# A change to a kernel

A Trainium2 kernel in Tile. Each change is traced through the code before it is run; then its result is given, and at the end why.

## The inputs

From the reference program:

~~~python
D_MODEL = 2048
BATCH = 1
SEQ = 256
DEPTH = 2
MEM_LEN = 256
EPS = 1e-6
ROPE_THETA = 10000.0
POOL_WINDOWS = (2, 4, 8, 16)
POOL_GROUPS = len(POOL_WINDOWS)
POOL_GC = D_MODEL // POOL_GROUPS
N_HEADS = 16
HEAD_DIM = D_MODEL // N_HEADS
IDX_HEADS = 16
IDX_DIM = 64
TOPK_MAX = 256
Q_BLOCK = 128
X_HEADS = 4
X_HEAD_DIM = 128
FFN_HIDDEN = ((8 * D_MODEL + 3 * 256 - 1) // (3 * 256)) * 256
ATTN_SPLITS = (N_HEADS * HEAD_DIM, HEAD_DIM, HEAD_DIM, IDX_HEADS * IDX_DIM, IDX_DIM, IDX_HEADS)
ATTN_IN = sum(ATTN_SPLITS)
N_POOL_LAYERS = (DEPTH + 1) // 2
N_ATTN_LAYERS = DEPTH // 2
HEAD_DIM_2 = 64
HALF_DIM = HEAD_DIM_2 // 2
N_MIXERS = 4
N_HEADS_PER_MIXER = 8
MIX_WIDTH = N_MIXERS * N_HEADS_PER_MIXER * HEAD_DIM_2
IN_COLS = 4 * MIX_WIDTH + N_HEADS_PER_MIXER
N_QK_NORMED = 3
RMS_EPS = 1e-6
DILATED_SEGMENTS = ((128, 1), (512, 4), (2048, 16))
MOBA_BLOCK = 256
MOBA_TOPK = 3
MOBA_Q_CHUNK = 64
NEG = -1e30
SCALE = HEAD_DIM_2 ** -0.5
_drawn_inputs = setup_inputs
def setup_inputs(seed=0):
    out = dict(first_inputs(seed))
    for name, value in second_inputs(seed + 1).items():
        if name != "x":
            out[name + "_2"] = value
    return out
def setup_inputs(seed=0):
    import zlib
    import numpy as np
    out = dict(_drawn_inputs(seed))
    spreads = {}
    factors = {'norm_xattn': 7.207,
     'norm_memory': 5.672,
     'norm_gain_2': 4.979,
     'q_norm_gain_2': 8.0,
     'k_norm_gain_2': 8.0}
    for name, (base, spread) in spreads.items():
        noise = np.random.default_rng([zlib.crc32(name.encode()), seed]).standard_normal(out[name].shape)
        drawn = base * np.exp(spread * noise) if base else spread * noise
        out[name] = jnp.asarray(drawn.astype(out[name].dtype))
    for name, factor in factors.items():
        out[name] = (out[name] * factor).astype(out[name].dtype)
    return out
~~~

## The kernel

This version passes the check below. Parts that the changes do not touch are left out, as marked.

~~~python
from contextlib import ExitStack
import numpy as np
import concourse.bacc as bacc
import concourse.bass as bass
import concourse.tile as tile
from concourse import mybir
from concourse.bass_utils import run_bass_kernel_spmd
F32 = mybir.dt.float32
F32R = mybir.dt.float32r
I32 = mybir.dt.int32
AF = mybir.ActivationFunctionType
OP = mybir.AluOpType
AX = mybir.AxisListType
S = 256
D = 2048
KC = 16
# ... lines 17 to 20 left out
RAW_BUFS, HL_BUFS = 4, 4
STAGES = ("pool", "x0", "f0", "dsa", "x1", "f1", "b0", "b1")
G_MIX, G_XA, G_FFN, G_MEM, G_FIN, G_2, G_PS = 0, 2, 4, 6, 7, 8, 10
C_ID, C_COLS, N_C1 = 0, 1, 2
C_CAUS, N_CD = 0, 3
# ... lines 26 to 28 left out
def _plan():
    p = []
    st = set(STAGES)
# ... lines 32 to 44 left out
    def ffn(i):
        h = 0
        for n in HB_PARTS:
            for j in range(h, h + n):
                p.append((("fg", i, j), 2048))
                p.append((("fu", i, j), 2048))
            for m in range(16):
                p.append((("fo", i, h, m), n * 128))
            h += n
    def dsa():
        p.append((("dki",), 1280))
        for j in range(8):
            p.append((("dqi", j), 2048))
        p.append((("dk",), 2048))
        p.append((("dv",), 2048))
        for j in range(16):
            p.append((("dq", j), 2048))
        for part in range(2):
            for j in range(8):
                p.append((("do", part, j), 2048))
    def blk(i):
        for j in range(16):
            p.append((("bg", i, j), 2048))
        p.append((("bf", i), 128))
        for m in (0, 2, 1, 3):
            for k in ("bq", "bk", "bv"):
                for j in range(4):
                    p.append(((k, i, m, j), 2048))
        for m in range(16):
            p.append((("bo", i, m), 12 * 128))
        for j in range(4):
            p.append((("bo2", i, j), 2048))
# ... lines 77 to 80 left out
    if "pool" in st:
        for g in range(4):
            p.append((("pw", g), 2048))
    if "x0" in st:
        xatt(0)
    if "f0" in st:
        ffn(0)
    if "dsa" in st:
        dsa()
    if "x1" in st:
        xatt(1)
    if "f1" in st:
        ffn(1)
    if "b0" in st:
        blk(0)
    if "b1" in st:
        blk(1)
    return p
class Net:
    def __init__(self, ctx, tc, A):
# ... lines 101 to 113 stand in the diff
            return A["w_" + k][key[1], key[2]]
        if k == "pw":
            return A["w_pw"][key[1]]
        if k == "fg":
            return A["w_fi"][key[1], key[2]]
        if k == "fu":
            return A["w_fi"][key[1], 44 + key[2]]
        if k == "fo":
            _, i, h, m = key
            n = dict(zip((0, 16, 32), HB_PARTS))[h]
            return A["w_fo"][i, m][:, h * 128:(h + n) * 128]
        if k in ("dki", "dk", "dv"):
            return A["w_" + k]
        if k in ("dqi", "dq"):
            return A["w_" + k][key[1]]
        if k == "do":
            return A["w_do"][key[1], key[2]]
        if k == "bg":
            return A["w_bg"][key[1], key[2]]
        if k == "bf":
            return A["w_bf"][key[1]]
        if k in ("bv", "bq", "bk"):
            return A["w_" + k][key[1], key[2], key[3]]
        if k == "bo":
            return A["w_bo"][key[1], key[2]]
        if k == "bo2":
            return A["w_bo2"][key[1], key[2]]
        raise KeyError(key)
    def _dma_to(self, n):
        while self.nd < min(n, len(self.plan)):
            key, o, f = self.plan[self.nd]
            t = self.wpool.tile([128, TF], F32, name="wraw", bufs=RAW_BUFS)
            self.nc.sync.dma_start(t[:, :f], self._wap(key)[:, o:o + f])
            self.raw[self.nd] = t
            self.nd += 1
# ... lines 149 to 170 stand in the diff
        return (*self.curt, o % tf)
    BUFS = {"t": 8, "fs2": 2, "P": 4, "PT": 3, "sq2": 4, "ny": 4, "rx": 4, "rot": 1, "QK": 3, "V2": 2}
    def tmp(self, tag="t", shape=(128, 256), dt=F32):
        pool = self.tpool if tag == "t" or shape[-1] <= 16 else self.ph
        return pool.tile(list(shape), dt, name=tag, tag=tag, bufs=self.BUFS.get(tag, 3))
    def hb(self, c, dt=F32R):
        return self.big.tile([128, 512], dt, name=f"hb{c}", tag=f"hb{c}", bufs=1)
    def ps(self, name):
        return self.psum.tile([128, 512], F32, name=name, tag=name, bufs={"mm": 3, "s": 2, "t": 2, "o": 1}[name])
    def ident(self, a=0, b=128):
        return self.cst[a:b, a:b]
    def tick(self):
        for g in list(self.gens):
            try:
                next(g)
            except StopIteration:
                self.gens.remove(g)
        if self.feed is not None:
            self.feed()
    def drain(self):
        while self.gens:
            self.tick()
# ... lines 193 to 198 stand in the diff
            hi, lo, o = self.w(key, off + i * 128)
            nc.tensor.matmul(ps, hi[:, o:o + 128], x, start=(i == 0), stop=False, skip_group_check=True)
            nc.tensor.matmul(ps[:, 256:512], lo[:, o:o + 128], x[:, 0:256], start=False,
# ... lines 202 to 207 stand in the diff
        for i, x in enumerate(xs):
            hi, lo, o = self.w(key, off + i * 128)
            p = ps[:, 0:256]
            nc.tensor.matmul(p, hi[:, o:o + 128], x[:, 0:256], start=(first and i == 0), stop=False)
            nc.tensor.matmul(p, hi[:, o:o + 128], x[:, 256:512], start=False, stop=False)
# ... lines 213 to 218 stand in the diff
            nc.tensor.matmul(ps[0:n, :], hi[:, o:o + n], x, start=(i == 0), stop=False, skip_group_check=True)
            nc.tensor.matmul(ps[0:n, 256:512], lo[:, o:o + n], x[:, 0:256], start=False,
# ... lines 221 to 226 stand in the diff
            wh, wl = hi[:, o:o + n], lo[:, o:o + n]
            for b in range(2):
                xh, xl = x[:, b * 128:b * 128 + 128], x[:, 256 + b * 128:256 + b * 128 + 128]
# ... lines 230 to 235 stand in the diff
        else:
            self.evq.append(fn)
            try:
                next(self.stat)
            except StopIteration:
                self.stat = None
# ... lines 242 to 244 left out
    def summed(self, ps, n=128):
        nc = self.nc
        b = self.tmp()
        nc.scalar.activation(b[0:n], ps[0:n, 256:512], AF.Copy)
        t = self.tmp()
        nc.vector.tensor_add(t[0:n], ps[0:n, 0:256], b[0:n])
        return t[0:n]
    def scaled(self, ps, R, out, n=128):
        self.nc.gpsimd.tensor_tensor(out, self.summed(ps, n), R[0:n], op=OP.mult)
    def unit(self, key, xs, fn):
        ps = self.mm_t(key, 0, xs)
        self.after(lambda: fn(ps))
# ... lines 257 to 269 stand in the diff
        if fast:
            nc.scalar.activation(q, src, AF.Square)
        else:
            nc.gpsimd.tensor_tensor(q, src, src, op=OP.mult)
        if not first:
            nc.gpsimd.tensor_tensor(acc, acc, q, op=OP.add)
    def rsqrt(self, y, v, n):
        nc = self.nc
        h = self.tmp("rsh", (128, n))
        i = self.tmp("rsi", (128, n), I32)
        t = self.tmp("rst", (128, n))
        nc.vector.tensor_scalar(h, v, -0.5, None, op0=OP.mult)
        nc.vector.tensor_scalar(i, v.bitcast(I32), 1, None, op0=OP.arith_shift_right)
        nc.vector.tensor_scalar(y.bitcast(I32), i, -1.0, float(0x5F3759DF), op0=OP.mult, op1=OP.add)
        for _ in range(4):
            nc.vector.tensor_mul(t, y, y)
            nc.vector.tensor_mul(t, t, h)
            nc.vector.scalar_tensor_tensor(y, t, 1.5, y, op0=OP.add, op1=OP.mult)
# ... lines 288 to 293 left out
    def bcast(self, out, r):
# ... lines 295 to 299 left out
        nc.scalar.activation(out, p[:, 0:256], AF.Copy)
    def norm_gen(self, acc, Rn, Rb):
        p = self.rowsum(acc)
        v = self.tmp("rsv", (128, 2))
        self.nc.vector.tensor_scalar(v, p, 1.0 / D, EPS, op0=OP.mult, op1=OP.add)
        self.rsqrt(Rn, v, 2)
        yield
        self.bcast(Rb, Rn)
    def norm2_gen(self, acc, acc2, Rn, Rb, X1b):
# ... lines 309 to 313 left out
        nc.vector.tensor_scalar(v, p, 1.0 / D, EPS, op0=OP.mult, op1=OP.add)
        self.rsqrt(r1, v, 2)
        p = self.rowsum(acc2)
# ... lines 317 to 319 left out
        nc.vector.tensor_scalar(v, v, 1.0, EPS, op0=OP.mult, op1=OP.add)
        self.rsqrt(r2, v, 2)
        nc.vector.tensor_mul(Rn, r1, r2)
        yield
        self.bcast(Rb, Rn)
        self.bcast(X1b, r1)
    def gain(self, n, c):
        return self.gains[:, n * 16 + c:n * 16 + c + 1]
    def prep(self, nxt, m, fast=False):
        if nxt is None:
            return
        x = self.XT[:, m, :]
        if nxt == "out":
            if m % 4 == 3:
# ... lines 334 to 344 stand in the diff
        self.sq_acc(self.acc, x, m == 0, fast and m % 2 == 1 or nxt == "stat")
    def new_norm(self):
# ... lines 347 to 352 stand in the diff
            self.stat = self.norm2_gen(self.acc, self.acc2, self.Rn, self.Rb, self.X1b)
        else:
            self.stat = self.norm_gen(self.acc, self.Rn, self.Rb)
    def resid(self, ps, m, nxt):
        nc = self.nc
# ... lines 358 to 360 left out
        self.prep(nxt, m)
    def resid_m(self, ps, m, nxt):
        x = self.XT[:, m, :]
        self.nc.vector.tensor_add(x, ps[:, 0:256], x)
        self.prep(nxt, m, True)
    QB = ((0, 128), (128, 384))
    def scores(self, fill, mask=None, maskr=None):
        nc = self.nc
        s = self.ps("s")
        P = self.tmp("P", (128, 384))
        fill(s)
        src = s
        if mask is not None:
            nc.vector.tensor_add(P, s[:, 0:384], mask)
            src = P
        nm = self.tmp("nm", (128, 2))
        sums = self.tmp("sums", (128, 2))
        for b, (lo, hi) in enumerate(self.QB):
            nc.vector.tensor_reduce(nm[:, b:b + 1], src[:, lo:hi], axis=AX.X, op=OP.max, negate=True)
            nc.scalar.activation(P[:, lo:hi], src[:, lo:hi], AF.Exp, bias=nm[:, b:b + 1], scale=1.0,
                                 accum_out=sums[:, b:b + 1])
        return P, sums
    def normed(self, ps):
        nc = self.nc
        P, sums = ps
        rec = self.tmp("rec", (128, 2))
        nc.vector.reciprocal(rec, sums)
        for b, (lo, hi) in enumerate(self.QB):
            nc.vector.tensor_scalar(P[:, lo:hi], P[:, lo:hi], rec[:, b:b + 1], None, op0=OP.mult)
        return P
    def turned(self, P):
        nc = self.nc
        pt = self.ps("t")
        for c in (0, 128, 256):
            nc.tensor.transpose(pt[:, c:c + 128], P[:, c:c + 128], self.ident())
        PT = self.tmp("PT", (128, 384))
        nc.scalar.activation(PT, pt[:, 0:384], AF.Copy)
        return PT
    def weighted(self, outs, Vs, PTs):
        nc = self.nc
        for o, V, PT in zip(outs, Vs, PTs):
            nc.tensor.matmul(o, V(0), PT[:, 0:256], start=True, stop=False, skip_group_check=True)
        for o, V, PT in zip(outs, Vs, PTs):
            nc.tensor.matmul(o[:, 128:256], V(1), PT[:, 256:384], start=False, stop=True, skip_group_check=True)
    def pair_gen(self, fills, Vs, outs, done, mask=None):
        a = self.scores(fills[0], mask)
        yield
        P0 = self.normed(a)
        a = self.scores(fills[1], mask)
        yield
        T0 = self.turned(P0)
        P1 = self.normed(a)
        yield
        T1 = self.turned(P1)
        yield
        o = outs()
        self.weighted(o, Vs, (T0, T1))
        done(o)
    def mem_prep(self, mload):
# ... lines 420 to 433 stand in the diff
        nc = self.nc
        KT = self.kvp[i].tile([128, 4, 256], F32, name=f"KT{i}")
        self.KT[i] = KT
        def ev(ps, j):
            nc.vector.scalar_tensor_tensor(KT[:, j, :], self.summed(ps), 128.0 ** -0.5, self.Mb, op0=OP.mult,
                                           op1=OP.mult)
        for j in range(4):
            self.unit(("xk", i, j), self.M, lambda ps, j=j: ev(ps, j))
    def kv_v(self, i, stat=None):
# ... lines 443 to 446 left out
        for j in range(4):
            self.mm_n(pp, ("xv", i, j), self.M[4 * j:4 * j + 4], 512, j == 0, j == 3)
            if stat is not None and j >= 2:
                next(stat, None)
            self.tick()
        for b in range(2):
            nc.vector.tensor_scalar(VN[:, b, :], pp[b], self.Mn[:, b:b + 1], None, op0=OP.mult)
    def pool_gen(self, pm):
# ... lines 455 to 462 stand in the diff
        yield
        for g in range(4):
            win = 2 << g
            for hf in range(2):
                c0 = 4 * g + 2 * hf
                h = cur = pm.tile([128, 2, 272], F32, name="pc", tag="pc", bufs=4)
                nc.vector.memset(cur[:, :, 0:16], 0.0)
                nc.gpsimd.tensor_tensor(cur[:, :, 16:272], self.XT[:, c0:c0 + 2, :],
                                        self.Rb[:, None, :].to_broadcast([128, 2, 256]), op=OP.mult)
# ... lines 472 to 476 left out
                while sh < win:
                    nx = pm.tile([128, 2, 272], F32, name="pc", tag="pc", bufs=4)
                    if 2 * sh < win:
                        nc.vector.memset(nx[:, :, 0:16], 0.0)
                    nc.vector.tensor_add(nx[:, :, 16:272], cur[:, :, 16:272], cur[:, :, 16 - sh:272 - sh])
                    cur = nx
                    sh *= 2
                d = pm.tile([128, 2, 256], F32, name="pd", tag="pd", bufs=1)
                nc.vector.tensor_mul(d, cur[:, :, 16:272], cnt[:, g:g + 1, :].to_broadcast([128, 2, 256]))
# ... lines 486 to 492 stand in the diff
            for c in range(4):
                m = 4 * g + c
                ps = self.mm_m(("pw", g), c * 512, self.X[4 * g:4 * g + 4])
                x = self.XT[:, m, :]
                self.nc.vector.scalar_tensor_tensor(x, ps[:, 0:256], self.gain(G_PS, m), x, op0=OP.mult,
                                                    op1=OP.add)
            for c in range(4):
                self.prep(nxt, 4 * g + c, True)
# ... lines 501 to 506 stand in the diff
                             start=True, stop=True)
        nm = self.tmp("nm", (128, 2))
        nc.vector.tensor_reduce(nm, s.rearrange("p (b k) -> p b k", b=2), axis=AX.X, op=OP.max, negate=True)
        P = self.tmp("P", (128, 512))
        sums = self.tmp("sums", (128, 2))
        for b in range(2):
            nc.scalar.activation(P[:, b * 256:b * 256 + 256], s[:, b * 256:b * 256 + 256], AF.Exp,
                                 bias=nm[:, b:b + 1], scale=1.0, accum_out=sums[:, b:b + 1])
        rec = self.tmp("rec", (128, 2))
        nc.vector.reciprocal(rec, sums)
        for b in range(2):
            nc.vector.tensor_scalar(P[:, b * 256:b * 256 + 256], P[:, b * 256:b * 256 + 256],
                                    rec[:, b:b + 1], None, op0=OP.mult)
        yield
        pt = self.ps("t")
        for b in range(2):
            for k in range(2):
                nc.tensor.transpose(pt[:, k * 256 + b * 128:k * 256 + b * 128 + 128],
                                    P[:, b * 256 + k * 128:b * 256 + k * 128 + 128], self.ident())
        PT = self.tmp("PT", (128, 512))
        nc.scalar.activation(PT, pt, AF.Copy)
        yield
        o = self.ps("o")[:, 0:256]
# ... lines 530 to 538 stand in the diff
            self.kv_k(i)
        self.O = [None] * 4
        self.softmax_tables()
# ... lines 542 to 555 stand in the diff
        h0 = 0
        for n in HB_PARTS:
            H = [None] * n
            for j in range(n):
                st = {}
                def ev_g(ps, st=st):
                    g = self.tmp()
                    nc.gpsimd.tensor_tensor(g, self.summed(ps), self.Rb, op=OP.mult)
                    sg = self.tmp()
                    nc.scalar.activation(sg, g, AF.Silu)
                    s2 = self.tmp("fs2")
                    nc.gpsimd.tensor_tensor(s2, sg, self.Rb, op=OP.mult)
                    st["s"] = s2
                def ev_u(ps, st=st, j=j, H=H):
                    h = self.tmp()
                    nc.vector.tensor_mul(h, self.summed(ps), st["s"])
                    H[j] = self.hb(j)
                    self.split(H[j], h)
# ... lines 574 to 587 stand in the diff
        parts, rest = [], two_pi
        for _ in range(3):
            q = 2.0 ** (7 - np.floor(np.log2(rest)))
            parts.append(float(np.floor(rest * q) / q))
            rest -= parts[-1]
        parts.append(float(np.float32(rest)))
        magic = 1.5 * 2 ** 23
        pi_below = float(np.nextafter(np.float32(np.pi), np.float32(0)))
        for name, col in (("a", 0), ("i", 1)):
            inv = self.cst[:, C_COLS * 128 + 2 * col:C_COLS * 128 + 2 * col + 1]
            sgn = self.cst[:, C_COLS * 128 + 2 * col + 1:C_COLS * 128 + 2 * col + 2]
            ang = self.tmp()
            nc.vector.tensor_scalar(ang, pf, inv, None, op0=OP.mult)
            k = self.tmp()
            nc.vector.tensor_scalar(k, ang, float(1.0 / two_pi), magic, op0=OP.mult, op1=OP.add)
# ... lines 603 to 610 stand in the diff
            nc.vector.tensor_scalar(sn, sn, sgn, None, op0=OP.mult)
            b = self.tmp()
            nc.vector.tensor_scalar(b, ang, -1.0, None, op0=OP.mult)
            nc.vector.tensor_tensor(b, b, ang, op=OP.min)
# ... lines 615 to 620 stand in the diff
            nc.sync.dma_start(rot[a:a + half], x[a + half:a + 2 * half])
            nc.sync.dma_start(rot[a + half:a + 2 * half], x[a:a + half])
        yield
        c = x.shape[1]
        cb, sb = (t[0:n, None, :].to_broadcast([n, c, 256]) for t in (cs, sn))
        nc.gpsimd.tensor_tensor(x, x, cb, op=OP.mult)
        nc.vector.tensor_tensor(rot, rot, sb, op=OP.mult)
        yield
        nc.vector.tensor_add(x, x, rot)
        if then:
            then()
    def dsa(self, nxt):
# ... lines 633 to 641 stand in the diff
        QI = dp.tile([128, 8, 256], F32, name="QI")
        WI = dp.tile([128, 2, 16], F32, name="WI")
        VT = dp.tile([128, 256], F32, name="VT")
        VA = dp.tile([128, 2, 128], F32, name="VA")
        MASK = dp.tile([128, 384], F32R, name="MASK")
        QA, O = [None] * 16, [None] * 16
        st = {"qi": 0}
        ready = []
        ps = self.mm_few(("dki",), 80)
        def ev_ki(ps):
            self.scaled(ps, self.Rb, KW[:, 0, :], 80)
# ... lines 653 to 655 left out
            def gen():
# ... lines 657 to 661 left out
                yield
                yield from self.rope_gen(KW[0:64, 0:1, :], KW[0:64, 1:2, :], 32, *self.ropes["i"], then, 64)
            self.gens.append(gen())
        self.after(lambda: ev_ki(ps))
        self.tick()
        def ev_qi(ps, j):
            self.scaled(ps, self.Rb, QI[:, j, :])
            if j % 4 == 3:
# ... lines 670 to 672 left out
                self.gens.append(self.rope_gen(QI[:, j - 3:j + 1, :], rot, 32, *self.ropes["i"], then))
        for j in range(8):
            self.unit(("dqi", j), self.X, lambda ps, j=j: ev_qi(ps, j))
            if j == 5:
                self.gens.append(self.index_gen(st, QI, KI, WI, MASK, cd))
        def ev_k(ps):
            self.scaled(ps, self.Rb, KA[:, 0, :])
            def then():
                nc.vector.tensor_scalar(KA[:, 0, :], KA[:, 0, :], 128.0 ** -0.5, None, op0=OP.mult)
            self.gens.append(self.rope_gen(KA[:, 0:1, :], KA[:, 1:2, :], 64, *self.ropes["a"], then))
        self.unit(("dk",), self.X, ev_k)
        def ev_v(ps):
            self.scaled(ps, self.Rb, VT)
# ... lines 686 to 692 left out
            self.gens.append(gen())
        self.unit(("dv",), self.X, ev_v)
        def heads_gen(h):
# ... lines 696 to 707 left out
            yield
            P = [self.normed(x) for x in a]
            yield
            T = [self.turned(x) for x in P]
            yield
# ... lines 713 to 715 left out
            for r in range(2):
                O[h + r] = self.hb(h + r)
                self.split(O[h + r], o[:, r * 256:r * 256 + 256])
        def feed():
            if st.get("mask") and ready and st["next"] + 1 in ready:
                self.gens.append(heads_gen(st["next"]))
# ... lines 722 to 724 left out
        def ev_q(ps, j):
            self.scaled(ps, self.Rb, QA[j][:, 0, :])
            self.gens.append(self.rope_gen(QA[j][:, 0:1, :], QA[j][:, 1:2, :], 64, *self.ropes["a"],
                                           lambda: ready.append(j)))
        for j in range(16):
            QA[j] = self.big.tile([128, 2, 256], F32, name=f"qa{j}", tag=f"hb{j}", bufs=1)
            self.unit(("dq", j), self.X, lambda ps, j=j: ev_q(ps, j))
            if j == 0:
                self.softmax_tables()
        while O[7] is None:
            self.tick()
        for part in range(2):
            if part:
# ... lines 738 to 743 stand in the diff
                    self.resid(ps, 2 * t + c, nxt if part else None)
                self.tick()
    def index_gen(self, st, QI, KI, WI, MASK, cd):
        nc = self.nc
        acc = self.ph.tile([128, 384], F32, name="iacc")
        nc.vector.tensor_copy(acc, cd)
        h = 0
        while h < 16:
            if st["qi"] * 8 <= h:
                yield
                continue
            rels = []
            for r in range(2):
# ... lines 757 to 761 left out
                rel = self.tmp("P", (128, 384))
                nc.scalar.activation(rel, s[:, 0:384], AF.Relu)
                rels.append(rel)
            yield
            for r in range(2):
                for b, (lo, hi) in enumerate(self.QB):
                    nc.vector.scalar_tensor_tensor(acc[:, lo:hi], rels[r][:, lo:hi], WI[:, b, h + r:h + r + 1],
                                                   acc[:, lo:hi], op0=OP.mult, op1=OP.add)
            h += 2
        for r in range(8):
            for b, (lo, hi) in enumerate(self.QB):
                m8 = self.tmp("m8", (128, 8))
                nc.vector.max(m8, acc[:, lo:hi])
                nc.vector.match_replace(acc[:, lo:hi], m8, acc[:, lo:hi], -3e38)
            if r % 3 == 2:
                yield
        nc.vector.tensor_scalar(acc, acc, -2e38, NEG, op0=OP.is_gt, op1=OP.mult)
        nc.vector.tensor_add(MASK, acc, cd)
        st["mask"] = True
    def hn_gen(self, x, gain, put):
# ... lines 782 to 784 left out
        yield
# ... lines 786 to 788 left out
        nc.scalar.activation(y, p, AF.Ln, scale=1.0 / 64, bias=self.eps)
        nc.scalar.activation(y, y, AF.Exp, scale=-0.5)
# ... lines 791 to 802 left out
        ps = self.mm_few(("bf", i), 8)
# ... lines 804 to 808 left out
        nc.scalar.activation(l, l, AF.Exp, scale=-1.0)
# ... lines 810 to 816 left out
    def block2(self, i, nxt):
        nc = self.nc
        bp = self.ph
        first = self.fin
# ... lines 821 to 872 left out
        for m in (0, 2, 1, 3):
# ... lines 874 to 879 left out
            def forget_rows(qk, T=T):
                t = T[qk] = bp.tile([128, 8, 256], F32, name=("QF", "KF")[qk], tag="QK", bufs=3)
                cum_b = self.cum[64:72, None, :].to_broadcast([8, 8, 256])
                lo, hi = ((64, 96), (96, 64))[qk]
# ... lines 884 to 889 left out
            def pairs_ready(m=m, T=T, V=V):
                for j in range(4):
                    pairs.append(lambda j=j: pair(m, j, T[0], T[1], V))
            def ev(ps, qk, j, m=m, T=T, left=left, roped=roped, V=V):
                if m == 1:
                    if qk == 0:
                        nc.vector.scalar_tensor_tensor(T[0][:, j, :], self.summed(ps), 0.125, self.Rb,
                                                       op0=OP.mult, op1=OP.mult)
                    else:
                        self.scaled(ps, self.Rb, T[1][:, j, :])
                    return
                x = rx[:, j, :] if m == 3 else T[qk][:, j, :]
                self.scaled(ps, self.Rb, x)
# ... lines 903 to 907 left out
                def put(gain, y):
                    if m == 3:
                        for r in range(2):
                            sl = slice(64 * r, 64 * r + 64)
                            nc.vector.scalar_tensor_tensor(T[qk][0:64, 2 * j + r, :], x[sl], gain[sl], y[sl],
                                                           op0=OP.mult, op1=OP.mult)
                    else:
                        nc.vector.scalar_tensor_tensor(x, x, gain, y, op0=OP.mult, op1=OP.mult)
                        left[qk] -= 1
                        if left[qk] == 0:
                            rot = self.tmp("rot", (128, 4, 256))
                            self.gens.append(self.rope_gen(T[qk], rot, 32, self.c2(C_COS, 2), self.c2(C_SIN, 2),
                                                           roped_one))
                self.gens.append(self.hn_gen(x, self.hg[:, g:g + 1], put))
            for qk in range(2):
                if m == 3:
                    forget_rows(qk)
                for j in range(4):
                    self.unit(("bq" if qk == 0 else "bk", i, m, j), self.X, lambda ps, qk=qk, j=j: ev(ps, qk, j))
            pp = [self.ps("mm"), self.ps("mm")]
            for j in range(4):
                self.mm_n(pp, ("bv", i, m, j), self.X[4 * j:4 * j + 4], 512, j == 0, j == 3)
                self.tick()
            nc.vector.tensor_scalar(V[:, 0, :], pp[0], self.Rn[:, 0:1], None, op0=OP.mult)
            nc.scalar.activation(V[:, 1, :], pp[1], AF.Copy, scale=self.Rn[:, 1:2])
            if m in (1, 3):
# ... lines 934 to 945 stand in the diff
        nc = self.nc
        zs, ls = [], []
        def score(r):
            q, k = qks[r]
            z = self.ps("st"[r])
# ... lines 951 to 956 left out
            a = self.tmp("P", (128, 384))
            nc.scalar.activation(a, z[:, 0:384], AF.Abs)
            nc.scalar.activation(a, a, AF.Exp, scale=-1.0)
            nc.scalar.activation(a, a, AF.Ln, bias=1.0)
            zs.append(z)
            ls.append(a)
        def logs(r):
            nc.vector.scalar_tensor_tensor(ls[r], zs[r][:, 0:384], 0.0, ls[r], op0=OP.max, op1=OP.add)
        def weights(r):
# ... lines 966 to 972 left out
            PT = self.tmp("PT", (128, 384))
            nc.scalar.activation(PT, z[:, 0:384], AF.Exp)
            return PT
        score(0)
        yield
        logs(0)
        score(1)
        yield
        T0 = weights(0)
        logs(1)
        yield
        T1 = weights(1)
        yield
# ... lines 986 to 988 left out
    def run(self):
        nc, tc, ctx, A = self.nc, self.tc, self.ctx, self.A
        st = STAGES
        ctx.enter_context(tc.manual_schedule())
        cp = ctx.enter_context(tc.tile_pool(name="const", bufs=1))
        self.stats = ctx.enter_context(tc.tile_pool(name="stats", bufs=1))
        self.tpool = ctx.enter_context(tc.tile_pool(name="tmp", bufs=2))
        self.psum = ctx.enter_context(tc.tile_pool(name="ps", bufs=1, space=bass.MemoryType.PSUM))
        self.wpool = ctx.enter_context(tc.tile_pool(name="w", bufs=1))
        self.big = big = ctx.enter_context(tc.tile_pool(name="big", bufs=1))
        self.XT = big.tile([128, KC, S], F32, name="XT")
        XOP = big.tile([128, KC, 512], F32R, name="XOP")
        self.X = [XOP[:, c, :] for c in range(KC)]
# ... lines 1002 to 1006 left out
        self.gfin2 = cp.tile([128, 16], F32, name="gfin2")
# ... lines 1008 to 1010 left out
        self.acc2 = cp.tile([128, 256], F32, name="acc2")
        nc.sync.dma_start(self.gains, A["gains"])
# ... lines 1013 to 1015 left out
        first = {"pool": "stat", "x0": G_XA, "f0": G_FFN, "dsa": G_MIX + 1, "x1": G_XA + 1, "f1": G_FFN + 1,
                 "b0": "fin", "b1": G_2 + 1}
        def begin():
            nc.sync.dma_start(self.cst, A["consts"])
            nc.sync.dma_start(self.hg, A["hgain"])
            nc.sync.dma_start(self.fbias, A["fbias"])
            nc.scalar.activation(self.identr, self.ident(), AF.Copy)
            nc.vector.tensor_scalar(self.hg[:, 0::2], self.hg[:, 0::2], 0.125, None, op0=OP.mult)
            nc.vector.tensor_mul(self.gfin2, self.gains[:, G_FIN * 16:G_FIN * 16 + 16],
# ... lines 1025 to 1032 stand in the diff
        def phase(name):
            return tc.tile_pool(name=name, bufs=1)
        with phase("b1") as self.b1:
            self.KT, self.VN = {}, {}
            with ExitStack() as c0:
                self.kvp = [c0.enter_context(phase("kv0")), self.b1]
                if "x0" in st or "x1" in st:
                    with phase("mload") as mload:
                        self.mem_prep(mload)
                begin()
                with phase("poolmix") as pm:
                    if "pool" in st:
                        self.gens.append(self.pool_gen(pm))
                    if "x0" in st:
                        self.kv_v(0, self.norm_gen(self.macc, self.Mn, self.Mb))
                        self.kv_k(0)
                        self.kv_k(1)
                    elif "x1" in st:
                        for _ in self.norm_gen(self.macc, self.Mn, self.Mb):
                            pass
                    self.drain()
                    if "pool" in st:
                        self.pool_mix(nxt("pool"))
# ... lines 1056 to 1067 stand in the diff
            if "f1" in st:
                with phase("ff1") as self.ph:
                    self.ffn(1, nxt("f1"))
        if "b0" in st or "b1" in st:
            with phase("b2") as self.ph:
                self.cst2 = self.ph.tile([128, N_C2 * 128], F32, name="cst2")
                nc.sync.dma_start(self.cst2, A["consts2"])
                self.stickr = self.ph.tile([128, 128], F32R, name="stickr")
                self.diagr = self.ph.tile([128, 128], F32R, name="diagr")
                m = self.tmp()
                nc.sync.dma_start(m, A["masks"])
                nc.scalar.activation(self.stickr, m[:, 0:128], AF.Copy)
                nc.scalar.activation(self.diagr, m[:, 128:256], AF.Copy)
                self.fin = "b0" in st
                if "b0" in st:
                    self.block2(0, nxt("b0"))
                if "b1" in st:
                    self.block2(1, nxt("b1"))
def _consts():
# ... lines 1087 to 1099 left out
    mult = ((dist >= 0) & (dist <= 128)) * 1 + ((dist >= 0) & (dist % 4 == 0)) + ((dist >= 0) & (dist % 16 == 0))
# ... lines 1101 to 1103 left out
    return {
        "consts": blocks(N_C1, a=(C_ID, np.eye(128)), b=(C_COLS, cols)),
        "constd": blocks(N_CD, a=(C_CAUS, caus), b=(C_CAUS + 2, caus)),
        "consts2": blocks(
# ... lines 1108 to 1110 left out
            g=(C_COS, np.cos(ang)), h=(C_SIN, np.sin(ang) * sgn[:, None])),
# ... lines 1112 to 1115 left out
def _cols(w, lo=0, hi=None):
# ... lines 1117 to 1170 left out
def _build(arrays):
    nc = bacc.Bacc("TRN2", target_bir_lowering=False, num_devices=1)
    A = {n: nc.dram_tensor(f"in_{n}_dram", v.shape, mybir.dt.from_np(v.dtype), kind="ExternalInput").ap()
         for n, v in arrays.items()}
    A["out"] = nc.dram_tensor("out_0_dram", (128, KC, S), F32, kind="ExternalOutput").ap()
# ... lines 1176 to 1186 left out
~~~

## The check

Each version is built for the chip and then run in the instruction-level simulator with its race detector on. The run must end, and the outputs must be finite and agree with the reference within bounds. A version can fail by a data race, a semaphore race, a deadlock, NaN or inf, wrong values, a read of memory that it has not written, or a refusal by the build. The simulator fills memory that was never written with NaN and refuses most reads of bytes that still belong to an earlier tile. Tile gives a tile its slot at its first write; tiles of one tag take their slots in the order in which the code first writes them, while other ready work may be reordered; a deadlock over slots is found when the kernel is built.

## Change 1, to the kernel above

~~~diff
--- before.py
+++ after.py
@@ -101,13 +101,14 @@
         self.tc, self.nc, self.A = tc, tc.nc, A
         self.ctx = ctx
         self.plan = [(key, o, min(_tf(key), f - o)) for key, f in _plan() for o in range(0, f, _tf(key))]
-        self.nd = self.ns = self.nx = 0
+        self.nd = self.ns = self.nl = self.nx = 0
         self.raw, self.hl = {}, {}
         self.cur = None
         self.gens = []
         self.evq = []
         self.stat = None
         self.feed = None
+        self.late = []
     def _wap(self, key):
         k, A = key[0], self.A
         if k in ("xk", "xv", "xq", "xo"):
@@ -149,22 +150,29 @@
     def _split_to(self, n):
         while self.ns < min(n, len(self.plan)):
             self._dma_to(self.ns + 1)
-            key, o, f = self.plan[self.ns]
+            f = self.plan[self.ns][2]
             t = self.raw.pop(self.ns)
             hi = self.wpool.tile([128, TF], F32R, name="whi", bufs=HL_BUFS)
+            self.nc.scalar.activation(hi[:, :f], t[:, :f], AF.Copy)
+            self.hl[self.ns] = (hi, t, f)
+            self.ns += 1
+    def _lo_to(self, n):
+        while self.nl < min(n, len(self.plan)):
+            self._split_to(self.nl + 1)
+            hi, t, f = self.hl[self.nl]
             lo = self.wpool.tile([128, TF], F32R, name="wlo", bufs=HL_BUFS)
-            self.nc.scalar.activation(hi[:, :f], t[:, :f], AF.Copy)
             self.nc.vector.tensor_sub(lo[:, :f], t[:, :f], hi[:, :f].bitcast(F32))
-            self.hl[self.ns] = (hi, lo)
-            self.ns += 1
+            self.hl[self.nl] = (hi, lo)
+            self.nl += 1
     def w(self, key, o):
         tf = _tf(key)
         want = (key, o // tf * tf)
         if self.cur != want:
             i = self.nx
             assert self.plan[i][:2] == want, (self.plan[i], want)
+            self._lo_to(i + HL_BUFS - 1)
             self._split_to(i + HL_BUFS)
-            self._dma_to(i + HL_BUFS + RAW_BUFS)
+            self._dma_to(i + HL_BUFS - 1 + RAW_BUFS)
             self.nx += 1
             self.cur = want
             self.curt = self.hl.pop(i)
@@ -193,6 +201,7 @@
     def softmax_tables(self):
         self.nc.scalar.preload_act_table_set("natural_log_exp_and_others")
     def mm_t(self, key, off, xs):
+        self.flush(1)
         nc, ps = self.nc, self.ps("mm")
         n = len(xs)
         for i, x in enumerate(xs):
@@ -202,6 +211,7 @@
                              stop=(i == n - 1), skip_group_check=True)
         return ps
     def mm_m(self, key, off, xs, ps=None, first=True, last=True):
+        self.flush(1)
         nc = self.nc
         ps = ps or self.ps("mm")
         n = len(xs)
@@ -213,6 +223,7 @@
             nc.tensor.matmul(p, lo[:, o:o + 128], x[:, 0:256], start=False, stop=(last and i == n - 1))
         return ps
     def mm_few(self, key, n):
+        self.flush(1)
         nc, ps = self.nc, self.ps("mm")
         for i, x in enumerate(self.X):
             hi, lo, o = self.w(key, i * n)
@@ -221,6 +232,7 @@
                              stop=(i == KC - 1), skip_group_check=True)
         return ps
     def mm_n(self, pp, key, xs, n, first=True, last=True):
+        self.flush(1)
         nc = self.nc
         for i, x in enumerate(xs):
             hi, lo, o = self.w(key, i * n)
@@ -230,6 +242,9 @@
                 nc.tensor.matmul(pp[b], xh, wh, start=(first and i == 0), stop=False)
                 nc.tensor.matmul(pp[b], xh, wl, start=False, stop=False)
                 nc.tensor.matmul(pp[b], xl, wh, start=False, stop=(last and i == len(xs) - 1))
+    def flush(self, keep=0):
+        while len(self.late) > keep:
+            self.late.pop(0)()
     def after(self, fn):
         if self.stat is None:
             fn()
@@ -257,13 +272,15 @@
         self.tick()
     def split(self, out, src, scale=None):
         nc = self.nc
+        hi, lo = out[:, 0:256], out[:, 256:512]
         if scale is None:
-            nc.scalar.activation(out[:, 0:256], src, AF.Copy)
-            nc.vector.tensor_sub(out[:, 256:512], src, out[:, 0:256].bitcast(F32))
+            nc.scalar.activation(hi, src, AF.Copy)
+            fn = lambda: nc.vector.tensor_sub(lo, src, hi.bitcast(F32))
         else:
-            nc.scalar.activation(out[:, 0:256], src, AF.Copy, scale=scale)
-            nc.vector.scalar_tensor_tensor(out[:, 256:512], src, scale, out[:, 0:256].bitcast(F32),
-                                           op0=OP.mult, op1=OP.subtract)
+            nc.scalar.activation(hi, src, AF.Copy, scale=scale)
+            fn = lambda: nc.vector.scalar_tensor_tensor(lo, src, scale, hi.bitcast(F32), op0=OP.mult,
+                                                        op1=OP.subtract)
+        self.late.append(fn)
     def sq_acc(self, acc, src, first, fast=False):
         nc = self.nc
         q = acc if first else self.tmp()
@@ -334,11 +351,12 @@
                 self.nc.sync.dma_start(self.A["out"][:, m - 3:m + 1, :], self.XT[:, m - 3:m + 1, :])
             return
         if nxt == "fin":
-            g = self.tmp()
-            self.nc.gpsimd.tensor_scalar(g, x, self.gain(G_FIN, m), None, op0=OP.mult)
             self.split(self.X[m], x, self.gfin2[:, m:m + 1])
             self.sq_acc(self.acc, x, m == 0)
-            self.sq_acc(self.acc2, g, m == 0)
+            q = self.tmp() if m else self.acc2
+            self.nc.scalar.activation(q, x, AF.Square, scale=self.gain(G_FIN, m))
+            if m:
+                self.nc.gpsimd.tensor_tensor(self.acc2, self.acc2, q, op=OP.add)
             return
         if nxt != "stat":
             self.split(self.X[m], x, self.gain(nxt, m))
@@ -347,6 +365,7 @@
         self.Rn = self.stats.tile([128, 2], F32, name="Rn", tag="Rn", bufs=2)
         self.Rb = self.stats.tile([128, 256], F32, name="Rb", tag="Rb", bufs=2)
     def start_norm(self, kind=None):
+        self.flush()
         self.new_norm()
         if kind == "fin":
             self.X1b = self.stats.tile([128, 256], F32, name="X1b", tag="X1b", bufs=1)
@@ -420,14 +439,21 @@
         nc = self.nc
         self.M = [self.hb(m) for m in range(16)]
         self.macc = self.b1.tile([128, 256], F32, name="macc")
+        ts = []
         for q in range(4):
             t = mload.tile([128, 4, 256], F32, name="mraw", tag="mraw", bufs=4)
             nc.sync.dma_start(t, self.A["memT"][:, q * 4:q * 4 + 4, :])
+            ts.append(t)
             self._dma_to(q + 1)
+        for q in range(4):
             for c in range(4):
                 m = q * 4 + c
-                self.split(self.M[m], t[:, c, :], self.gain(G_MEM, m))
-                self.sq_acc(self.macc, t[:, c, :], m == 0)
+                self.split(self.M[m], ts[q][:, c, :], self.gain(G_MEM, m))
+                self.sq_acc(self.macc, ts[q][:, c, :], m == 0)
+                self.flush(1)
+            self._split_to(q + 1)
+            self._lo_to(q + 1)
+        self.flush()
         self.Mn = self.b1.tile([128, 2], F32, name="Mn")
         self.Mb = self.b1.tile([128, 256], F32, name="Mb")
     def kv_k(self, i):
@@ -455,8 +481,12 @@
         nc = self.nc
         cnt = pm.tile([128, 4, 256], F32, name="cnt")
         nc.sync.dma_start(cnt, self.A["cnt"])
-        for _ in range(4):
-            yield
+        yield
+        for m in range(KC):
+            self.prep("stat", m)
+            if m % 8 == 7:
+                yield
+        yield
         self.new_norm()
         for _ in self.norm_gen(self.acc, self.Rn, self.Rb):
             yield
@@ -486,7 +516,9 @@
                 nc.vector.tensor_sub(d, d, hk[:, :, 16:272])
                 for c in range(2):
                     self.split(self.X[c0 + c], d[:, c, :], self.gain(G_MIX, c0 + c))
-                yield
+                self.flush()
+                if g > 1 or hf:
+                    yield
     def pool_mix(self, nxt):
         for g in range(4):
             pss = []
@@ -501,6 +533,8 @@
     def xatt_gen(self, i, h, Q):
         nc = self.nc
         KT, VN = self.KT[i], self.VN[i]
+        if h < 3 or i == 0:
+            yield
         s = self.ps("s")
         for b in range(2):
             nc.tensor.matmul(s[:, b * 256:b * 256 + 256], Q[:, b * 128:b * 128 + 128], KT[:, h, :],
@@ -530,9 +564,11 @@
         for k in range(2):
             nc.tensor.matmul(o, VN[:, k, h * 128:h * 128 + 128], PT[:, k * 256:k * 256 + 256],
                              start=(k == 0), stop=(k == 1))
-        self.O[h] = self.hb(h) if i else self.oxp.tile([128, 512], F32R, name=f"ox{h}")
-        self.split(self.O[h], o)
+        O = self.O
+        O[h] = self.hb(h) if i else self.oxp.tile([128, 512], F32R, name=f"ox{h}")
+        self.split(O[h], o)
     def xattn(self, i, nxt):
+        nc = self.nc
         self.start_norm()
         if i not in self.KT:
             self.kv_v(i)
@@ -542,14 +578,25 @@
         for h in range(4):
             Q = self.tmp("rx")
             def ev(ps, Q=Q, h=h):
-                self.scaled(ps, self.Rb, Q)
+                nc.vector.tensor_mul(Q, self.summed(ps), self.Rb)
                 self.gens.append(self.xatt_gen(i, h, Q))
             self.unit(("xq", i, h), self.X, ev)
         if i == 0:
             self.kv_v(1)
-        self.drain()
+            self.drain()
+        pss = {}
+        while self.gens:
+            if self.O[2] is not None and not pss:
+                self.flush()
+                pss = {m: self.mm_m(("xo", i, 0), m * 512, self.O[0:3], last=False) for m in range(2)}
+            self.tick()
+        self.flush()
         for m in range(16):
-            self.resid_m(self.mm_m(("xo", i, m // 4), m % 4 * 512, self.O), m, nxt)
+            if m in pss:
+                ps = self.mm_m(("xo", i, 0), m * 512 + 384, self.O[3:4], pss[m], first=False)
+            else:
+                ps = self.mm_m(("xo", i, m // 4), m % 4 * 512, self.O)
+            self.resid_m(ps, m, nxt)
     def ffn(self, i, nxt):
         nc = self.nc
         self.start_norm()
@@ -574,14 +621,18 @@
                 self.unit(("fg", i, h0 + j), self.X, ev_g)
                 self.unit(("fu", i, h0 + j), self.X, ev_u)
             last = h0 + n == 44
+            self.flush()
             for m in range(16):
                 self.unit(("fo", i, h0, m), H, lambda ps, m=m: self.resid(ps, m, nxt if last else None))
             h0 += n
-    def rope_tables(self):
-        nc = self.nc
-        pi = self.tmp("P", (128, 256), I32)
+    def rope_gen0(self):
+        nc = self.nc
+        self.cd = self.rt.tile([128, N_CD * 128], F32, name="cd")
+        nc.sync.dma_start(self.cd, self.A["constd"])
+        pi = self.rt.tile([128, 256], I32, name="pi")
         nc.sync.dma_start(pi, self.A["positions"].to_broadcast([128, 256]))
-        pf = self.tmp("PT")
+        pf = self.rt.tile([128, 256], F32, name="pf")
+        yield
         nc.vector.tensor_copy(pf, pi)
         self.ropes = {}
         two_pi = 2.0 * np.pi
@@ -603,8 +654,8 @@
             nc.vector.tensor_scalar(k, k, -magic, None, op0=OP.add)
             for part in parts:
                 nc.vector.scalar_tensor_tensor(ang, k, -part, ang, op0=OP.mult, op1=OP.add)
-            sn = self.ph.tile([128, 256], F32, name="sin" + name)
-            cs = self.ph.tile([128, 256], F32, name="cos" + name)
+            sn = self.rt.tile([128, 256], F32, name="sin" + name)
+            cs = self.rt.tile([128, 256], F32, name="cos" + name)
             a = self.tmp()
             nc.vector.tensor_scalar(a, ang, pi_below, -pi_below, op0=OP.min, op1=OP.max)
             nc.scalar.activation(sn, a, AF.Sin)
@@ -615,6 +666,7 @@
             nc.vector.tensor_scalar(b, b, float(np.pi / 2), None, op0=OP.add)
             nc.scalar.activation(cs, b, AF.Sin)
             self.ropes[name] = (cs, sn)
+            yield
     def rope_gen(self, x, rot, half, cs, sn, then=None, n=128):
         nc = self.nc
         for a in range(0, n, 2 * half):
@@ -633,9 +685,7 @@
         nc = self.nc
         self.start_norm()
         dp = self.ph
-        cd = dp.tile([128, N_CD * 128], F32, name="cd")
-        nc.sync.dma_start(cd, self.A["constd"])
-        self.rope_tables()
+        cd = self.cd
         KW = dp.tile([80, 2, 256], F32, name="KW")
         KI = dp.tile([128, 256], F32, name="KI")
         KA = dp.tile([128, 2, 256], F32, name="KA")
@@ -738,6 +788,7 @@
                 while O[15] is None:
                     self.tick()
                 self.feed = None
+            self.flush()
             for t in range(8):
                 for c in range(2):
                     ps = self.mm_t(("do", part, t), c * 1024, O[8 * part:8 * part + 8])
@@ -934,12 +985,14 @@
                 pairs_ready()
         while any(y is None for y in Y[0:12]):
             self.tick()
+        self.flush()
         for m in range(16):
             self.resid(self.mm_t(("bo", i, m), 0, Y[0:12]), m, None)
             self.tick()
         while pairs or self.gens:
             self.tick()
         self.feed = None
+        self.flush()
         for m in range(16):
             self.resid_m(self.mm_m(("bo2", i, m // 4), m % 4 * 512, Y[12:16]), m, nxt)
     def stick_gen(self, qks, Vs, outs, done):
@@ -1025,8 +1078,10 @@
                                  self.gains[:, G_2 * 16:G_2 * 16 + 16])
             for q in range(4):
                 nc.sync.dma_start(self.XT[:, 4 * q:4 * q + 4, :], A["xT"][:, 4 * q:4 * q + 4, :])
-            for m in range(KC):
-                self.prep(first[st[0]], m)
+            if st[0] != "pool":
+                for m in range(KC):
+                    self.prep(first[st[0]], m)
+                self.flush()
         def nxt(s):
             k = st.index(s) + 1
             return first[st[k]] if k < len(st) else "out"
@@ -1056,12 +1111,16 @@
                 if "x0" in st:
                     with phase("ox") as self.oxp, phase("xa0") as self.ph:
                         self.xattn(0, nxt("x0"))
-            if "f0" in st:
-                with phase("ff0") as self.ph:
-                    self.ffn(0, nxt("f0"))
-            if "dsa" in st:
-                with phase("dsa") as self.ph:
-                    self.dsa(nxt("dsa"))
+            with phase("rt") as self.rt:
+                if "dsa" in st:
+                    self.gens.append(self.rope_gen0())
+                if "f0" in st:
+                    with phase("ff0") as self.ph:
+                        self.ffn(0, nxt("f0"))
+                self.drain()
+                if "dsa" in st:
+                    with phase("dsa") as self.ph:
+                        self.dsa(nxt("dsa"))
             if "x1" in st:
                 with phase("xa1") as self.ph:
                     self.xattn(1, nxt("x1"))
~~~

### Trace

1. Hunks in order.
- `__init__`: counter `nl`, list `late`.
- `_split_to`/`_lo_to`/`w`: the hi and lo halves of the weights are produced separately; tags `wraw`, `whi`, `wlo`, HL_BUFS = RAW_BUFS = 4.
- `mm_t`, `mm_m`, `mm_few`, `mm_n`: `self.flush(1)` at the top.
- `flush`, `split`: the lo subtract becomes a closure in `late`.
- `prep("fin")`: `acc2` is fed by a ScalarE Square with scale.
- `start_norm`: flushes all.
- `mem_prep`: four loads first, then splits, then weight lookahead.
- `pool_gen`: statistics move in; `self.flush()` after each pair of splits.
- `xatt_gen`/`xattn`: an extra yield, Q on VectorE, early `xo` partials in `pss`, flushes.
- `ffn`, `dsa`, `block2`: flush before the consuming loops.
- `rope_gen0`: tables, `cd`, `pi`, `pf` move to pool `rt`.
- `run`: preps are skipped for pool; `rt` is opened around f0 and dsa.

2. Weight slots. At index i, `_lo_to(i+3)` writes lo through i+2, `_split_to(i+4)` writes hi through i+3, and `_dma_to(i+7)` loads raw through i+6. At i=0, `mem_prep` has left nd=ns=nl=4; raw 4, 5, 6 take slots of 0, 1, 2, whose subtracts are emitted. At a middle i=100, raw 103..106 are four tiles and hi 100..103 are four. hi 103 replaces hi 99, whose matmuls are already emitted. At the end `min(n, len(self.plan))` stops every loop. The popped `hl[i]` already has its lo, since nl ≥ i+3. The ring is closed.

3. Can a consumer read an unwritten lo half because `flush(1)` leaves one closure? X is read after `start_norm`, which calls `self.flush()`. M is flushed at the end of `mem_prep`. H has a flush before the `fo` loop; O in dsa has one before each part; Y has one before each of its two loops. In `pool_gen` the two splits are followed by `self.flush()`. Every printed consumer is covered.

4. Do deferred subtracts read a changed source? `prep` passes `x = self.XT[:, m, :]`; the next change of that slice follows a `start_norm`. In `pool_gen` the source is `d`, tag `pd`, bufs=1; the next `tensor_mul(d, ...)` is on VectorE as well, and the flush precedes it.

5. Tag `t` in ffn: `h` stays held while `ev_g` takes four tiles (two in `summed`, g, sg) and `ev_u` three. That makes 8 with the held one, against `"t": 8`; earlier ones are finished by emitted work. `rope_gen0` adds temporaries, but only one slot is pinned by a closure, and slots come from a free pool. No jam follows here.

6. `fin`: for m=0 q is `acc2`, written by Square; for m>0 GpSimd adds an SBUF temporary. GpSimd meets no PSUM, and a [P,1] pointer scale is an ACTIVATE operand. In `xattn`, `summed(ps)` is SBUF and `Rb` is SBUF, legal for VectorE.

7. `rope_gen0`: `cd`, `pi`, `pf` are written before their reads; `self.drain()` completes both tables before `self.dsa`. The phase gains `pi` and `pf`, 2 KiB per partition in dsa; the total cannot be formed from the printed lines.

8. PSUM tag `o` has one buffer. `xatt_gen` ends with `self.split(O[h], o)`, and the subtract that reads PSUM `o` is now only a closure. Is it issued before the next head writes `o`? Run `xattn(0)`. `start_norm` sets `stat`, and `norm_gen` has one yield. Unit 0 queues ev0. Unit 1 meets StopIteration; lines 242-244 are hidden, but the queue can only be served there, which appends g0 and g1 together. That unit's tick takes both through the first yield. Unit 2's tick: g0 and g1 scores, g2 first yield. Unit 3's tick: g0 and g1 transposes, g2 scores, g3 first yield.

9. Next is `kv_v(1)`, j=0: `mm_n`, then the tick. g0 issues its `o` matmuls and the hi copy, and appends L0. g1 at once takes `self.ps("o")` and issues its matmuls, with no flush between. g2 transposes. g3 issues its `s` matmuls and VectorE `tensor_reduce(nm, s...)`. Only at j=1 does `self.flush(1)` emit L0.

10. In code order, TensorE has o(1), then s(3); VectorE has reduce(3), then L0. o(1) needs the only `o` slot, which is free after L0. L0 stands behind reduce(3), which needs s(3), which stands behind o(1). VectorE is strict FIFO, and the Trainium skill (TensorE: Matmul & The Clock Gate) states that matmuls keep program order. So the emitted order is a cycle. It opens if the scheduler lifts L0 ahead of reduce(3), since L0 itself needs only hi(0). `ctx.enter_context(tc.manual_schedule())` points to the written order being kept; its exact effect is not in the printed lines.

11. `xattn(1)`: g3 skips its first yield, so g2 and g3 finish in one tick and `gens` empties before `pss` is filled. Its last two ticks hold no VectorE work before the final flush; L0 then releases o(1), and so on, without a cycle of engines. The partial path is idle and harmless.

12. dsa: both closures of a pair read `o`, and `flush(1)` leaves one, so the next pair's `o` matmul can also precede a release. The same dependence recurs there.

13. Weighing: values, lo halves and weight slots close. The only serious finding is the single `o` slot in `xattn(0)`, a cycle in written order that the build would meet as a slot deadlock. Readiness-based reordering could still dissolve it, so the forecast is a deadlock with substantial room for a pass.

Verdict before the run: it deadlocks (chance of passing: 45 in 100).

### Result

The version deadlocked.

~~~text
DeadlockException: Deadlock detected!
Tile o_1723 (needed by I-1724, InstMatmult from kernel.py::565) is waiting for a slot of tag 'o' (without tag= or offset=, a tile's tag is its name) of pool 'ps' (bufs=1); all of that tag's slots are held by o_1718.
Tile wraw_1753 (needed by I-1754, InstDMACopy from kernel.py::147) is waiting for a slot of tag 'wraw' (without tag= or offset=, a tile's tag is its name) of pool 'w' (bufs=4); all of that tag's slots are held by wraw_1607, wraw_1629, wraw_1686, wraw_1704.
If the tiles on a line above must be live at the same time, raise bufs= for their tag or give some of them another tag.
  line 1242, in kernel: nc = _build(arrays)
  line 1235, in _build: with ExitStack() as outer:
~~~

## Trying a fix

Steps 9 and 10 found this: `o_1723` is the next head's output, `o_1718` the one whose subtract still waits in `late`; the stalled `wraw_1753` likely follows from the same block. The release must precede every new `o`; `ps` also covers step 12 and `block2`.

~~~diff
--- before.py
+++ after.py
@@ -185,4 +185,6 @@
         return self.big.tile([128, 512], dt, name=f"hb{c}", tag=f"hb{c}", bufs=1)
     def ps(self, name):
+        if name == "o":
+            self.flush()
         return self.psum.tile([128, 512], F32, name=name, tag=name, bufs={"mm": 3, "s": 2, "t": 2, "o": 1}[name])
     def ident(self, a=0, b=128):
~~~

Every closure that reads the single `o` buffer is now emitted before the next `o` tile is written, so its release no longer stands behind that tile's dependents. Closures call no `ps`, their hi copies are already emitted, and no slot is added. Deferral remains between takes of `o`. The remaining risk is a second fault in later phases, such as left-out code of `block2` that the first deadlock hid. A pass is likely. Chance of passing: 77 in 100.

The patched version passed the check.

The run confirms that the build now orders every instruction and that the outputs hold; the patched version was not run on a chip. The patch cures the fault. It orders somewhat more than the fault needs: each claim of `o` empties all of `late`, closures that do not read `o` included. That `ps` "also covers step 12 and `block2`" is a guess at left-out lines where those tiles are claimed. No run tested either site alone.

## Why change 1 failed

Deciding rule, from the message: a tile waits while its tag's slots are all held. With one buffer, the last read of `o` must not depend, through data or through the order of an engine, on the next claim or on work issued behind it. That matmuls keep program order comes from the Trainium skill (TensorE: Matmul & The Clock Gate). In the passing kernel, `split` issued its subtract at once, so the read of `o` always came before the next head's claim.

On a chip. The build stops while the instructions are being ordered, so no program exists and nothing reaches a chip.

The trace in hindsight. The forecast was right. Steps 8 to 10 decided it.

Step 8 rested on left-out lines for serving `evq`, step 10 on a guess about `manual_schedule`, and step 12 on the partly hidden `heads_gen`. The result settles step 10's doubt: nothing lifted the subtract ahead. Step 7's open space total is settled by the patched version: it was built and passed, and its patch adds no tile, so the change's tiles fit. Step 12's second site was never seen to fail by itself: the build of the failing version stopped at the first, and the patched version flushes wherever `o` is claimed through `ps`.

To carry over. When a change defers the last read of a tile whose tag has one buffer, check whether the read is emitted before the next claim of that tag. If it is not, check that no in-order engine holds, ahead of that read, work that depends on the claiming write or on anything issued behind it.
